# A change to a kernel

A Trainium2 kernel in Tile for eight cores. Each change is traced through the code before it is run; then its result is given, and at the end why.

## The inputs

From the reference program:

~~~python
D_MODEL = 1024
BATCH = 1
SEQ = 128
DEPTH = 2
DEC_BATCH = 1
DEC_SEQ = 1024
PAST_LEN = 128
GRID_W = 64
HEAD_DIM = 64
N_ATT_HEADS = 4
ATT_WIDTH = N_ATT_HEADS * 2 * HEAD_DIM
N_FOURIER_GROUPS = 4
FOURIER_GROUP_DIM = 64
FOURIER_WIDTH = N_FOURIER_GROUPS * FOURIER_GROUP_DIM
N_GMLP_HEADS = 4
GMLP_HEAD_DIM = 64
GMLP_WIDTH = N_GMLP_HEADS * GMLP_HEAD_DIM
CHUNK = 128
MIX_WIDTH = ATT_WIDTH + FOURIER_WIDTH + GMLP_WIDTH
IN_WIDTH = 4 * ATT_WIDTH + 2 * FOURIER_WIDTH + 3 * GMLP_WIDTH
ROPE_THETA = 10000.0
DEEPNORM_ALPHA = (2.0 * DEPTH) ** 0.25
DEEPNORM_BETA = (8.0 * DEPTH) ** -0.25
LN_EPS = 1e-5
RMS_EPS = 1e-5
BLOCK_Q = 128
kernel_name = 'hybrid_diffattn_fnet_gmlp_flow_step'
_drawn_inputs = setup_float32
def setup_float32(seed: int = 0) -> dict:
    key = jax.random.key(0)
    ks = jax.random.split(key, 20)
    f32 = jnp.float32
    def nrm(k, shape, s):
        return jax.random.normal(k, shape, f32) * s
    return {
        'x_prompt': nrm(ks[0], (BATCH, SEQ, D_MODEL), 1.0),
        'x_sample': nrm(ks[1], (DEC_BATCH, DEC_SEQ, D_MODEL), 1.0),
        'c': nrm(ks[2], (DEC_BATCH, D_MODEL), 1.0),
        'cache_k': nrm(ks[3], (DEC_BATCH, DEPTH, N_ATT_HEADS, PAST_LEN, 2 * HEAD_DIM), 1.0),
        'cache_v': nrm(ks[4], (DEC_BATCH, DEPTH, N_ATT_HEADS, PAST_LEN, 2 * HEAD_DIM), 1.0),
        'c_ctx': nrm(ks[5], (D_MODEL,), 1.0),
        'w_ada': nrm(ks[6], (DEPTH, D_MODEL, 3 * D_MODEL), D_MODEL ** -0.5),
        'b_ada': nrm(ks[7], (DEPTH, 3 * D_MODEL), 0.02),
        'w_in': nrm(ks[8], (DEPTH, D_MODEL, IN_WIDTH), D_MODEL ** -0.5),
        'w_out': nrm(ks[9], (DEPTH, MIX_WIDTH, D_MODEL), DEEPNORM_BETA * MIX_WIDTH ** -0.5),
        'lam_q1': nrm(ks[10], (DEPTH, HEAD_DIM), 0.1),
        'lam_k1': nrm(ks[11], (DEPTH, HEAD_DIM), 0.1),
        'lam_q2': nrm(ks[12], (DEPTH, HEAD_DIM), 0.1),
        'lam_k2': nrm(ks[13], (DEPTH, HEAD_DIM), 0.1),
        'subln_w': 1.0 + nrm(ks[14], (DEPTH, 2 * HEAD_DIM), 0.02),
        'fourier_w': nrm(ks[15], (DEPTH, N_FOURIER_GROUPS, FOURIER_GROUP_DIM, FOURIER_GROUP_DIM), FOURIER_GROUP_DIM ** -0.5),
        'gmlp_ws': nrm(ks[16], (DEPTH, N_GMLP_HEADS, CHUNK, CHUNK), CHUNK ** -0.5),
        'gmlp_bs': nrm(ks[17], (DEPTH, N_GMLP_HEADS, CHUNK), 0.02),
        'ln_g': 1.0 + nrm(ks[18], (DEPTH, D_MODEL), 0.02),
        'ln_b': nrm(ks[19], (DEPTH, D_MODEL), 0.02),
    }
def setup_float32(seed=0):
    import zlib
    import numpy as np
    out = dict(_drawn_inputs(seed))
    spreads = {}
    factors = {'cache_k': 6.319,
     'cache_v': 5.984,
     'lam_q1': 8.0,
     'lam_k1': 8.0,
     'lam_q2': 5.034,
     'lam_k2': 4.164,
     'subln_w': 8.0,
     'gmlp_bs': 8.0}
    for name, (base, spread) in spreads.items():
        noise = np.random.default_rng([zlib.crc32(name.encode()), seed]).standard_normal(out[name].shape)
        drawn = base * np.exp(spread * noise) if base else spread * noise
        out[name] = __import__('jax').numpy.asarray(drawn.astype(out[name].dtype))
    for name, factor in factors.items():
        out[name] = (out[name] * factor).astype(out[name].dtype)
    return out
def setup_inputs():
    return {k: jnp.asarray(v).astype(jnp.bfloat16) for k, v in setup_float32(0).items()}
~~~

## The kernel

This version passes the check below. Parts that the changes do not touch are left out, as marked.

~~~python
import math
import numpy as np
import ml_dtypes
import concourse.bass as bass
from concourse import mybir
BF = mybir.dt.bfloat16
F32 = mybir.dt.float32
I32 = mybir.dt.int32
ALU = mybir.AluOpType
ACTF = mybir.ActivationFunctionType
AX = mybir.AxisListType
G8 = [list(range(8))]
SH = ("core_a", "core_b", "hbm")
R = 144
ALPHA = 4.0 ** 0.25
EPS = 1e-5
# ... lines 17 to 23 left out
def _consts():
# ... lines 25 to 34 left out
    per = np.zeros((8, 128, 288 + 2048), np.float64)
# ... lines 36 to 55 left out
def kernel(tc, ins, outs):
    nc = tc.nc
    V, S, T, P, Y = nc.vector, nc.scalar, nc.tensor, nc.gpsimd, nc.sync
# ... lines 59 to 61 left out
    with tc.sbuf_pool(name="w", bufs=1) as W, tc.sbuf_pool(name="a", bufs=1) as A, \
            tc.sbuf_pool(name="t", bufs=1) as B, tc.psum_pool(name="ps", bufs=2) as PS:
        def zt(shape=None, dt=F32):
            return PS.tile(shape or [128, 512], dt, tag="z", name="z")
# ... lines 66 to 72 stand in the diff
            def dep(a, b, why):
                tc.add_manual_dep(a.ins, b.ins.name, mybir.DependencyInfo(mybir.DependencyClass.Sync, mybir.DependencyReason.DATA), reason=why)
            def ld(out, in_, after=None):
                i = Y.dma_start(out=out, in_=in_)
                if len(chain) >= DEPTH:
                    dep(i, chain[-DEPTH], "bounded load queue")
                if after is not None:
                    dep(i, after, "load order")
                chain.append(i)
            vr = A.tile([22, 128], BF, name="vr")
# ... lines 83 to 97 stand in the diff
                if name in "kvqg" and len(name) == 1:
                    pair = "kv" if name in "kv" else "qg"
                    if pair not in win[l]:
                        win[l][pair] = W.tile([128, 8, 1024], BF, name=f"w{pair}{l}", tag=f"w{pair}")
# ... lines 102 to 105 left out
                src = ins["w_in"][l, :, c0:c0 + n].rearrange("(k p) c -> p k c", p=128)
# ... lines 107 to 109 left out
            def load_wout(l):
                t = W.tile([128, 8, 1024], BF, name=f"wout{l}", tag="wout")
                src = ins["w_out"][l].rearrange("(k p) c -> p k c", p=128)
# ... lines 113 to 117 left out
            per = W.tile([128, 288 + 2048], BF, name="per")
            per_src = d_per[bass.ds(pid, 1), :, :].rearrange("a p c -> (a p) c")
            ident = com[:, 0:128]
            perm = com[:, 128:256]
            cosT = per[:, 0:128]
            sinT = per[:, 128:256]
            onesk = W.tile([128, 128], BF, name="onesk")
            V.memset(onesk[:], 1.0 / 1024)
            ones1 = W.tile([128, 128], BF, name="ones1")
# ... lines 127 to 132 stand in the diff
            V.tensor_copy(cT[:], cT_ps[:])
            ce = A.tile([128, 16], F32, name="ce")
            S.activation(ce[:], cT[:, 0:16], ACTF.Tanh, scale=0.5)
            V.tensor_scalar(ce[:], ce[:], 0.5, 0.5, ALU.mult, ALU.add)
            sc = A.tile([128, 2, 8], BF, name="sc")
            V.tensor_mul(sc[:].rearrange("p a b -> p (a b)"), cT[:, 0:16], ce[:])
            def mod_mine(l):
                mp = zt([128, 3, 2])
                for t in range(3):
                    for k in range(8):
                        T.matmul(mp[:, t, :], wada[l][:, k, t * 128:(t + 1) * 128], sc[:, :, k], start=(k == 0), stop=(k == 7))
                mm = A.tile([128, 3, 2], F32, name=f"mm{l}")
                return mm, V.tensor_add(mm[:], mp[:], cT[:, 16 + 3 * l:19 + 3 * l].unsqueeze(2).to_broadcast([128, 3, 2]))
            def gather(dst, src, stream, pattern="R p f -> S p R f"):
                with tc.collective(replica_groups=G8, shared_outs=[dst], sems=1, stream=stream) as cc:
                    (recv,) = cc.sems
                    cc.remote_dma_broadcast_einops(dst, src, remote_sem=recv, repeat=pattern)
                    cc.wait_inc(recv, 16, acquire=[dst])
            modg = [A.tile([128, 8, 6], F32, name=f"modg{l}") for l in range(2)]
            m0, m0i = mod_mine(0)
            gather(modg[0][:], m0[:].rearrange("p a b -> p (a b)"), "m")
            ld(per[:, 0:288], per_src[:, 0:288], m0i)
# ... lines 155 to 166 stand in the diff
            wf = A.tile([128, 2, 2, 128], BF, name="wf")
            V.memset(wf[:], 0.0)
            bsT = W.tile([128, 2, 2, R], BF, name="bsT")
            bsf = A.tile([128, 2, 2, 128], BF, name="bsf")
            def load_cache(l):
                ld(out=ck[:, l], in_=ins["cache_k"][0, l].rearrange("h k d -> k h d"))
                ld(out=cv[:, l], in_=ins["cache_v"][0, l].rearrange("h k d -> k h d"))
            load_cache(0)
            def load_small(l):
                ld(out=gw[:, l], in_=ins["gmlp_ws"][l].rearrange("h p q -> p h q"))
                for half in range(2):
                    ld(
                        out=wf[half * 64:half * 64 + 64, l, :, half * 64:half * 64 + 64],
                        in_=ins["fourier_w"][l].rearrange("(p h) m e -> h m p e", h=2)[half])
                    ld(
                        out=bsf[half * 64:half * 64 + 64, l, :, :],
                        in_=ins["gmlp_bs"][l].rearrange("(p h) q -> h p q", h=2)[half].unsqueeze(0).to_broadcast([64, 2, 128]))
            def load_lnp(l):
                g_ = W.tile([128, 1024], BF, name=f"gR{l}", tag="gR")
                b_ = W.tile([128, 1024], BF, name=f"bR{l}", tag="bR")
                ld(out=g_[:], in_=ins["ln_g"][l:l + 1, :].to_broadcast([128, 1024]))
# ... lines 188 to 252 stand in the diff
                V.tensor_copy(v2T[:], v2p[:])
                ones2 = A.tile([2, 128], F32, name="ones2")
                V.memset(ones2[:], 1.0)
                lp = A.tile([2, 2, 64], F32, name="lp")
# ... lines 257 to 261 left out
                V.tensor_sub(nl[:], ls[:, 1:2], ls[:, 0:1])
                i2 = A.tile([2, 2], F32, name="i2")
                V.tensor_scalar_mul(i2[:], ident[0:2, 0:2], nl[:, 0:1])
                nlp = zt([128, 2])
# ... lines 266 to 271 stand in the diff
            subs = W.tile([128, 2], F32, name="subs")
            lam_init = [0.8 - 0.6 * math.exp(-0.3 * l) for l in range(2)]
            ckT = W.tile([128, 2, 4, 128], BF, name="ckT")
            wsT = W.tile([128, 2, 4, 128], BF, name="wsT")
            wsTo = W.tile([128, 2, 4, 16], BF, name="wsTo")
            cw = W.tile([128, 2, 2, 2, 128], BF, name="cw")
            pidv = V.partition_id()
            def trans4(src, dst):
                pp = zt([128, 4, 128], BF)
                for h in range(4):
                    T.transpose(pp[:, h, :], src[:, h, :], ident)
                V.tensor_copy(dst, pp[:])
            def params_b(l):
                trans4(gw[:, l], wsT[:, l])
                V.tensor_copy(wsTo[:, l], wsT[:, l, :, bass.ds(pidv * 16, 16)])
                V.tensor_copy(bsT[:, l, :, 0:128], bsf[:, l])
                V.tensor_copy(bsT[:, l, :, 128:R], bsf[:, l, :, bass.ds(pidv * 16, 16)])
                pp = zt([128, 2, 2, 128])
                for pr in range(2):
                    for j in range(2):
                        T.matmul(pp[:, pr, j, :], com[:, 256 + j * 128:384 + j * 128], wf[:, l, pr, :], start=True, stop=True)
# ... lines 293 to 298 stand in the diff
                mg = modg[l][:].rearrange("p r (j m) -> p (r j) m", m=2)
                s1 = B.tile([128, 8, 2], F32, tag="s1", name="s1")
                V.tensor_scalar_add(s1[:], mg[:, 8:16, :], 1.0)
# ... lines 302 to 315 stand in the diff
                def rowproj(ps_ap, wt, c0, n):
                    for k in range(8):
                        T.matmul(ps_ap, hT[:, k, 0:128], wt[:, k, c0:c0 + n], start=(k == 0), stop=(k == 7))
                def ctxproj(ps_ap, wt, col):
# ... lines 320 to 337 left out
                kall = W.tile([128, 8, 576], BF, name="kall", tag="kall")
# ... lines 339 to 348 left out
                vall = W.tile([128, 8, 576], BF, name="vall", tag="vall")
# ... lines 350 to 365 left out
                if l == 0:
                    for nme, c0 in RL:
                        load_win(0, nme, c0, 256)
                    load_win(0, "g", 1536, 512)
                    ld(per[:, 288:], per_src[:, 288:])
                    load_small(0)
                    load_wout(0)
                    gR, bR = load_lnp(0)
                    load_wada(1)
                    for nme, c0, n in (("k", 512, 512), ("v", 1024, 512), ("q", 0, 512)):
                        load_win(1, nme, c0, n)
                    load_cache(1)
                    for nme, c0 in RL:
                        load_win(1, nme, c0, 256)
# ... lines 380 to 386 stand in the diff
                rowproj(s[:, 0:256], w["f"], 0, 256)
                rowproj(s[:, 512:768], w["m"], 0, 256)
                for t in range(4):
# ... lines 390 to 394 left out
                fall = W.tile([128, 8, 320], BF, name="fall", tag="fall")
                gather(fall[:], pf[:], "f")
                sg = B.tile([128, 8, R], BF, tag="sg", name="sg")
                uT = B.tile([128, 2, R], BF, tag="uT", name="uT")
                mT = B.tile([128, 8, R], BF, tag="mT", name="mT")
                osb = B.tile([128, 4, 128], BF, tag="osb", name="osb")
                def gate_pair(wt, c0, a):
                    z = zt([128, 2, R])
                    for t in range(2):
                        proj(z[:, t, :], wt, c0 + t * 128)
                    if a is None:
                        S.activation(uT[:], z[:], ACTF.Copy, scale=0.5)
                        return
                    e = B.tile([128, 2, R], F32, tag="th", name="th", bufs=2)
                    S.activation(e[:], z[:], ACTF.Tanh, scale=0.5)
                    V.scalar_tensor_tensor(sg[:, a:a + 2, :], e[:], 1.0, z[:], ALU.add, ALU.mult)
# ... lines 411 to 420 stand in the diff
                    ss = B.tile([128, 1], F32, tag=tag + "_s", name="ss", bufs=2)
                    S.activation(junk[:], o_ps, ACTF.Square, accum_out=ss[:])
                    e_ = B.tile([128, 1], F32, tag=tag + "_e", name="e_", bufs=2)
                    P.tensor_tensor(e_[:], s0[:], s0[:], ALU.mult)
                    P.tensor_scalar(e_[:], e_[:], 128.0 * EPS, ss[:, 0:1], ALU.mult, ALU.add)
                    P.tensor_tensor(e_[:], e_[:], mhalf[:, 0:1], ALU.pow)
                    d = B.tile([128, 128], BF, tag=tag + "_D", name="dr", bufs=4)
                    P.tensor_scalar(d[:], ident, e_[:, 0:1], 1.0, ALU.mult, ALU.mult)
                    return d
                def soft(sv, n, tag, bufs):
# ... lines 431 to 433 left out
                    sm = B.tile([128, 1], F32, tag=tag + "_m", name="sm", bufs=4)
                    S.activation(pe[:], sv, ACTF.Exp, bias=ng[:, 0:1], accum_out=sm[:])
                    return pe, sm
                kcf = B.tile([128, 4, 8, 16], BF, tag="kcf", name="kcf")
# ... lines 438 to 458 stand in the diff
                        z = zt([128, 128])
                        for h in range(4):
                            T.matmul(z[32 * h:32 * h + 32, :], qcp[ms, h, :],
# ... lines 462 to 508 stand in the diff
                        T.matmul(o[:, 0:128], vn[:, h, :], wsT[:, l, h, :], start=True, stop=True)
                        T.matmul(o[:, 128:R], vn[:, 4 + h, :], wsTo[:, l, h, :], start=True, stop=True)
                    gt_ = B.tile([128, 2, R], BF, tag="gt_", name="gt_")
# ... lines 512 to 547 stand in the diff
                    s = st()
                    ms = slice(64 * m, 64 * m + 64)
                    T.matmul(s[:, 1024:1152], qr[ms, h, :], ckT[ms, l, h, :], start=True, stop=True)
# ... lines 551 to 555 left out
                def sexp(a):
                    s, ng, h, m = a
                    pe = B.tile([128, 1152], BF, tag="ls_p", name="pe", bufs=4)
                    sm = B.tile([128, 1], F32, tag="ls_m", name="sm", bufs=4)
                    S.activation(pe[:], s[:, 0:1152], ACTF.Exp, bias=ng[:, 0:1], accum_out=sm[:])
                    probs[h, m] = (pe, sm)
                def blocks(h, d, aT, j0, n, copy):
                    tp = zt([128, 4, 128])
                    for j in range(n):
                        blk = slice((j0 + j) * 128, (j0 + j + 1) * 128)
                        T.matmul(tp[:, j, :], probs[h, 0][0][:, blk], ident, start=True, stop=False)
# ... lines 567 to 573 stand in the diff
                        a0 = smax(h + 1, 0)
                    blocks(h, d, aT, 0, 4, S.copy)
                    if h < 3:
                        sexp(a0)
# ... lines 578 to 596 stand in the diff
                        P.tensor_scalar(gd[:, k, :], ident, mg[:, 16 + k, 0:1], 1.0, ALU.mult, ALU.mult)
                    for i in range(2):
                        gp = zt()
                        T.matmul(gp[:], ones1[:], gd[:, 4 * i:4 * i + 4, :], start=True, stop=True)
# ... lines 601 to 655 stand in the diff
                op = zt([128, 4, 128])
                for h in range(4):
                    T.matmul(op[:, h, :], osb[:, h, :], drs[h][:], start=True, stop=True)
                    if h % 2:
                        V.scalar_tensor_tensor(mT[:, h - 1:h + 1, 0:128], op[:, h - 1:h + 1, :], subs[:, l:l + 1], sg[:, h - 1:h + 1, 0:128], ALU.mult, ALU.mult)
                s = st()
# ... lines 662 to 667 stand in the diff
                    V.tensor_mul(rr[:, sl], s[:, sl], gB[:, sl])
                    V.scalar_tensor_tensor(rr[:, sl], xr[:, sl], ALPHA, rr[:, sl], ALU.mult, ALU.add)
                m, rs = rstd_rows(rr[:], "lnr")
                xn = B.tile([128, 1024], BF, tag="xr", name="xr", bufs=2)
# ... lines 672 to 675 left out
                xr = xn
                store_ctx()
                if l == 0:
                    nrm = norm_rows(xr[:])
# ... lines 680 to 684 left out
~~~

## The check

Each version is built for the chip and then run in the instruction-level simulator with its race detector on. The run must end, and the outputs must be finite and agree with the reference within bounds. A version can fail by a data race, a semaphore race, a deadlock, NaN or inf, wrong values, a read of memory that it has not written, or a refusal by the build. The simulator fills memory that was never written with NaN and refuses most reads of bytes that still belong to an earlier tile. Tile gives a tile its slot at its first write; tiles of one tag take their slots in the order in which the code first writes them, while other ready work may be reordered; a deadlock over slots is found when the kernel is built.

## Change 1, to the kernel above

~~~diff
--- before.py
+++ after.py
@@ -66,7 +66,6 @@
         def st():
             return PS.tile([128, 1536], F32, tag="S", name="S")
         ET = mybir.EngineType
-        S.preload_act_table_set("exp_and_others")
         with tc.manual_schedule(engines={ET.PE, ET.Activation, ET.DVE, ET.SP}):
             DEPTH = 3
             chain = []
@@ -83,15 +82,16 @@
             S.dma_start(out=vr[0:8, :], in_=ins["c"][0, :].rearrange("(a b) -> a b", b=128))
             S.dma_start(out=vr[8:16, :], in_=ins["c_ctx"][:].rearrange("(a b) -> a b", b=128))
             S.dma_start(out=vr[16:22, :], in_=ins["b_ada"][:, :].rearrange("l (a b) -> (l a) b", b=128))
+            S.preload_act_table_set("exp_and_others")
             com = W.tile([128, 512], BF, name="com")
             Y.dma_start(out=com[:], in_=d_common[:, :])
             wada = [W.tile([128, 8, 384], BF, name=f"wada{l}", tag="wada") for l in range(2)]
             def load_wada(l, raw=False):
                 (Y.dma_start if raw else ld)(out=wada[l][:], in_=ins["w_ada"][l].rearrange("(k p) c -> p k c", p=128))
-            load_wada(0, True)
             xr = B.tile([128, 1024], BF, name="xr", tag="xr", bufs=2)
             xc0 = A.tile([16, 1024], BF, name="xc0")
             Y.dma_start(out=xr[:], in_=ins["x_sample"][0])
+            load_wada(0, True)
             Y.dma_start(out=xc0[:], in_=ins["x_prompt"][0])
             win = [{}, {}]
             def load_win(l, name, c0, n, after=None):
@@ -127,6 +127,58 @@
             V.memset(ones1[:], 1.0)
             mhalf = W.tile([128, 16], F32, name="mhalf")
             V.memset(mhalf[:], -0.5)
+            def warm(n):
+                z = zt()
+                for _ in range(n):
+                    T.matmul(z[:], onesk[:], wz[:], start=True, stop=True)
+            wz = W.tile([128, 512], BF, name="wz")
+            V.memset(wz[:], 0.0)
+            warm(8)
+            def rstd_rows(src, name):
+                p = src.shape[0]
+                bs = B.tile([p, 2, 6], F32, tag=name + "_b", name=name + "b")
+                for i in range(2):
+                    V.bn_stats(bs[:, i, :], src[:, 512 * i:512 * i + 512])
+                mv = B.tile([p, 2], F32, tag=name + "_m", name=name + "m")
+                V.bn_aggr(mv[:], bs[:].rearrange("p a b -> p (a b)"))
+                ve = B.tile([p, 1], F32, tag=name + "_v", name=name + "v")
+                V.tensor_scalar_add(ve[:], mv[:, 1:2], EPS)
+                rs = B.tile([p, 1], F32, tag=name + "_r", name=name + "r")
+                P.tensor_tensor(rs[:], ve[:], mhalf[0:p, 0:1], ALU.pow)
+                return mv[:, 0:1], rs[:, 0:1]
+            def norm_rows(src):
+                m, rs = rstd_rows(src, "ln" + str(src.shape[0]))
+                n = B.tile([src.shape[0], 1024], BF, tag="nrm" + str(src.shape[0]), name="nrm")
+                V.tensor_scalar(n[:], src, m, rs, ALU.subtract, ALU.mult)
+                return n
+            def bl(t, n):
+                return t.unsqueeze(2).to_broadcast([t.shape[0], t.shape[1], n])
+            def bm(t, n):
+                return t.unsqueeze(1).to_broadcast([t.shape[0], n, t.shape[1]])
+            def norm_cols(src, out):
+                sq = B.tile([128, 8, 16], BF, tag="csq", name="csq")
+                hi = B.tile([128, 8, 16], BF, tag="chi", name="chi")
+                P.tensor_copy(hi[:], src)
+                P.tensor_tensor(sq[:], src, src, ALU.mult)
+                yield
+                yield
+                ps = zt([128, 2, 16])
+                for i, t in enumerate((hi, sq)):
+                    for k in range(8):
+                        T.matmul(ps[:, i, :], onesk[:], t[:, k, :], start=(k == 0), stop=(k == 7))
+                m = B.tile([128, 2, 16], F32, tag="cm", name="cm")
+                S.copy(m[:], ps[:])
+                v_ = B.tile([128, 16], F32, tag="cv_", name="cv_")
+                P.tensor_tensor(v_[:], m[:, 0, :], m[:, 0, :], ALU.mult)
+                P.tensor_tensor(v_[:], m[:, 1, :], v_[:], ALU.subtract)
+                P.tensor_scalar(v_[:], v_[:], EPS, 1.0, ALU.add, ALU.mult)
+                rs = B.tile([128, 16], F32, tag="crs", name="crs")
+                P.tensor_tensor(rs[:], v_[:], mhalf[:], ALU.pow)
+                t = B.tile([128, 8, 16], F32, tag="ct", name="ct")
+                P.tensor_tensor(t[:], src, bm(m[:, 0, :], 8), ALU.subtract)
+                P.tensor_tensor(t[:], t[:], bm(rs[:], 8), ALU.mult)
+                out.append(t)
+            nrm = norm_rows(xr[:])
             cT_ps = zt([128, 22], BF)
             T.transpose(cT_ps[:], vr[:], ident[0:22, 0:22])
             cT = A.tile([128, 22], F32, name="cT")
@@ -155,12 +207,12 @@
             load_win(0, "v", 1024, 512, after=m0i)
             load_win(0, "q", 0, 512)
             v2 = A.tile([34, 128], BF, name="v2")
-            S.dma_start(out=v2[0:16, :], in_=ins["ln_g"][:, :].rearrange("l (a b) -> (l a) b", b=128))
-            S.dma_start(out=v2[16:32, :], in_=ins["ln_b"][:, :].rearrange("l (a b) -> (l a) b", b=128))
-            S.dma_start(out=v2[32:34, :], in_=ins["subln_w"][:, :])
+            P.dma_start(out=v2[0:16, :], in_=ins["ln_g"][:, :].rearrange("l (a b) -> (l a) b", b=128))
+            P.dma_start(out=v2[16:32, :], in_=ins["ln_b"][:, :].rearrange("l (a b) -> (l a) b", b=128))
+            P.dma_start(out=v2[32:34, :], in_=ins["subln_w"][:, :])
             lamt = A.tile([2, 4, 64], BF, name="lamt")
             for i, n in enumerate(["lam_q1", "lam_k1", "lam_q2", "lam_k2"]):
-                S.dma_start(out=lamt[:, i, :], in_=ins[n][:, :])
+                P.dma_start(out=lamt[:, i, :], in_=ins[n][:, :])
             ck = A.tile([128, 2, 4, 128], BF, name="ck")
             cv = W.tile([128, 2, 4, 128], BF, name="cv")
             gw = A.tile([128, 2, 4, 128], BF, name="gw")
@@ -188,65 +240,17 @@
                 ld(out=b_[:], in_=ins["ln_b"][l:l + 1, :].to_broadcast([128, 1024]))
                 return g_, b_
             RL = (("f", 2048), ("m", 2816), ("gf", 2304), ("u", 2560), ("gm", 3072))
-            def rstd_rows(src, name):
-                p = src.shape[0]
-                bs = B.tile([p, 2, 6], F32, tag=name + "_b", name=name + "b")
-                for i in range(2):
-                    V.bn_stats(bs[:, i, :], src[:, 512 * i:512 * i + 512])
-                mv = B.tile([p, 2], F32, tag=name + "_m", name=name + "m")
-                V.bn_aggr(mv[:], bs[:].rearrange("p a b -> p (a b)"))
-                ve = B.tile([p, 1], F32, tag=name + "_v", name=name + "v")
-                V.tensor_scalar_add(ve[:], mv[:, 1:2], EPS)
-                rs = B.tile([p, 1], F32, tag=name + "_r", name=name + "r")
-                P.tensor_tensor(rs[:], ve[:], mhalf[0:p, 0:1], ALU.pow)
-                return mv[:, 0:1], rs[:, 0:1]
-            def rsqrt(v, n, name):
-                y = B.tile([128, n], F32, tag=name + "_y", name="y")
-                i = B.tile([128, n], I32, tag=name + "_i", name="i")
-                V.tensor_scalar(i[:], v.bitcast(I32), 1, None, ALU.arith_shift_right)
-                V.tensor_scalar(y[:].bitcast(I32), i[:], -1.0, float(0x5F3759DF), ALU.mult, ALU.add)
-                t = B.tile([128, n], F32, tag=name + "_t", name="t")
-                for _ in range(3):
-                    V.tensor_mul(t[:], y[:], y[:])
-                    V.tensor_mul(t[:], t[:], v)
-                    V.tensor_scalar(t[:], t[:], -0.5, 1.5, ALU.mult, ALU.add)
-                    V.tensor_mul(y[:], y[:], t[:])
-                return y
-            def norm_rows(src):
-                m, rs = rstd_rows(src, "ln" + str(src.shape[0]))
-                n = B.tile([src.shape[0], 1024], BF, tag="nrm" + str(src.shape[0]), name="nrm")
-                V.tensor_scalar(n[:], src, m, rs, ALU.subtract, ALU.mult)
-                return n
-            def bl(t, n):
-                return t.unsqueeze(2).to_broadcast([t.shape[0], t.shape[1], n])
-            def bm(t, n):
-                return t.unsqueeze(1).to_broadcast([t.shape[0], n, t.shape[1]])
-            def norm_cols(src):
-                sq = B.tile([128, 8, 16], BF, tag="csq", name="csq")
-                hi = B.tile([128, 8, 16], BF, tag="chi", name="chi")
-                V.tensor_copy(hi[:], src)
-                V.tensor_mul(sq[:], src, src)
-                ps = zt([128, 2, 16])
-                for i, t in enumerate((hi, sq)):
-                    for k in range(8):
-                        T.matmul(ps[:, i, :], onesk[:], t[:, k, :], start=(k == 0), stop=(k == 7))
-                m = B.tile([128, 2, 16], F32, tag="cm", name="cm")
-                V.tensor_copy(m[:], ps[:])
-                v_ = B.tile([128, 16], F32, tag="cv_", name="cv_")
-                V.tensor_mul(v_[:], m[:, 0, :], m[:, 0, :])
-                V.scalar_tensor_tensor(v_[:], m[:, 1, :], EPS, v_[:], ALU.add, ALU.subtract)
-                rs = rsqrt(v_[:], 16, "crs")
-                t = B.tile([128, 8, 16], F32, tag="ct", name="ct")
-                V.tensor_sub(t[:], src, bm(m[:, 0, :], 8))
-                V.tensor_mul(t[:], t[:], bm(rs[:], 8))
-                return t
             xcp = zt([128, 8, 16], BF)
             for k in range(8):
                 T.transpose(xcp[:, k, :], xc0[:, k * 128:(k + 1) * 128], ident[0:16, 0:16])
             xc = B.tile([128, 8, 16], F32, tag="xc", name="xc", bufs=2)
             V.tensor_copy(xc[:], xcp[:])
-            nrm = norm_rows(xr[:])
-            nc0 = norm_cols(xc[:])
+            n16 = norm_rows(xc0[:])
+            xcn_ = zt([128, 8, 16], BF)
+            for k in range(8):
+                T.transpose(xcn_[:, k, :], n16[:, k * 128:(k + 1) * 128], ident[0:16, 0:16])
+            nc0 = B.tile([128, 8, 16], F32, tag="ct", name="ct")
+            V.tensor_copy(nc0[:], xcn_[:])
             def params_a():
                 v2p = zt([128, 34], BF)
                 T.transpose(v2p[:], v2[:], ident[0:34, 0:34])
@@ -266,6 +270,7 @@
                 T.matmul(nlp[:], ones2[:], i2[:], start=True, stop=True)
                 for l in range(2):
                     V.tensor_scalar_add(nlam[:, l:l + 1], nlp[:, l:l + 1], -lam_init[l])
+                    V.tensor_scalar_mul(idL[:, l, :], ident, nlam[:, l:l + 1])
                     V.tensor_scalar_mul(subs[:, l:l + 1], v2T[:, 32 + l:33 + l], (1.0 - lam_init[l]) * 0.5 * math.sqrt(128.0))
             v2T = A.tile([128, 34], F32, name="v2T")
             nlam = W.tile([128, 2], F32, name="nlam")
@@ -293,6 +298,9 @@
                 V.tensor_scalar_mul(cw[:, l], pp[:], 0.5)
             qcp = W.tile([128, 4, 32], BF, name="qcp")
             V.memset(qcp[:], 0.0)
+            idL = W.tile([128, 2, 128], BF, name="idL")
+            params_a()
+            warm(8)
             for l in range(2):
                 w = win[l]
                 lat = l == 1
@@ -302,14 +310,15 @@
                 hT = B.tile([128, 8, R], BF, tag="hT", name="hT")
                 V.tensor_mul(nc0[:], nc0[:], bl(s1[:, :, 1], 16))
                 V.tensor_add(hT[:, :, 128:R], nc0[:], bl(mg[:, 0:8, 1], 16))
-                np_ = zt([128, 8, 128], BF)
+                npb = [zt([128, 4, 128], BF) for _ in range(2)]
                 for k in range(8):
-                    T.transpose(np_[:, k, :], nrm[:, k * 128:(k + 1) * 128], ident)
+                    T.transpose(npb[k % 2][:, k // 2, :], nrm[:, k * 128:(k + 1) * 128], ident)
                 for k in range(8):
+                    src = npb[k % 2][:, k // 2, :]
                     if k % 2 == 0:
-                        V.tensor_scalar(hT[:, k, 0:128], np_[:, k, :], s1[:, k, 0:1], mg[:, k, 0:1], ALU.mult, ALU.add)
+                        V.tensor_scalar(hT[:, k, 0:128], src, s1[:, k, 0:1], mg[:, k, 0:1], ALU.mult, ALU.add)
                     else:
-                        S.activation(hT[:, k, 0:128], np_[:, k, :], ACTF.Identity, bias=mg[:, k, 0:1], scale=s1[:, k, 0:1])
+                        S.activation(hT[:, k, 0:128], src, ACTF.Identity, bias=mg[:, k, 0:1], scale=s1[:, k, 0:1])
                 def proj(ps_ap, wt, col):
                     for k in range(8):
                         T.matmul(ps_ap, wt[:, k, col:col + 128], hT[:, k, :], start=(k == 0), stop=(k == 7))
@@ -380,7 +389,6 @@
                     load_win(1, "g", 1536, 512)
                     load_small(1)
                     trans4(ck[:, 0], ckT[:, 0])
-                    params_a()
                 pf = B.tile([128, 320], BF, tag="pf", name="pf")
                 vm = B.tile([128, 8, 64], BF, tag="vm", name="vm")
                 s = st()
@@ -411,10 +419,8 @@
                 def weights(s0, s1_, tag):
                     r1 = B.tile([128, 1], F32, tag=tag + "_r", name="r1", bufs=2)
                     V.reciprocal(r1[:], s1_[:])
-                    c_ = B.tile([128, 1], F32, tag=tag + "_c", name="c_", bufs=2)
-                    V.scalar_tensor_tensor(c_[:], s0[:], nlam[:, l:l + 1], r1[:], ALU.mult, ALU.mult)
                     d = B.tile([128, 128], BF, tag=tag + "_d", name="d1", bufs=2)
-                    P.tensor_scalar(d[:], ident, c_[:, 0:1], 1.0, ALU.mult, ALU.mult)
+                    V.tensor_scalar(d[:], idL[:, l, :], s0[:, 0:1], r1[:, 0:1], ALU.mult, ALU.mult)
                     return d
                 def rms_diag(o_ps, s0, tag):
                     junk = B.tile([128, 128], BF, tag=tag + "_j", name="junk", bufs=2)
@@ -438,21 +444,19 @@
                 zcf = B.tile([128, 4, 8, 16], BF, tag="zcf", name="zcf")
                 vc = B.tile([128, 512], BF, tag="vc", name="vc")
                 kc = B.tile([128, 4, 128], BF, tag="kc", name="kc")
-                def ctx_keys():
+                def tr4(src):
+                    z = zt([128, 4, 128], BF)
+                    for t in range(4):
+                        T.transpose(z[:, t, :], src[:, t].rearrange("p r i -> p (r i)"), ident)
+                    return z
+                ready = set()
+                def ctx_phases(xc, last):
                     P.tensor_copy(kcf[:], kall[:, :, 512:576].rearrange("p r (t i) -> p t r i", t=4))
                     P.tensor_copy(zcf[:], vall[:, :, 512:576].rearrange("p r (t i) -> p t r i", t=4))
-                    zp = zt([128, 4, 128], BF)
-                    for t in range(4):
-                        T.transpose(zp[:, t, :], zcf[:, t].rearrange("p r i -> p (r i)"), ident)
-                    S.copy(vc[:], zp[:].rearrange("p a b -> p (a b)"))
-                    kp = zt([128, 4, 128], BF)
-                    for h in range(4):
-                        T.transpose(kp[:, h, :], kcf[:, h].rearrange("p r i -> p (r i)"), ident)
-                    S.copy(kc[:], kp[:])
-                def store_ctx():
-                    Y.dma_start(out=outs[3][0, l].rearrange("h k d -> k h d"), in_=vc[:].rearrange("p (h d) -> p h d", h=4))
-                    Y.dma_start(out=outs[2][0, l].rearrange("h k d -> k h d"), in_=kc[:])
-                def ctx_attention():
+                    xa = B.tile([128, 8, 16], F32, tag="xa", name="xa")
+                    P.tensor_scalar(xa[:], xc[:], ALPHA, 0.0, ALU.mult, ALU.add)
+                    yield
+                    yield
                     pr = []
                     for m in range(2):
                         ms = slice(64 * m, 64 * m + 64)
@@ -462,47 +466,116 @@
                                      kcf[ms, h].rearrange("p r i -> p (r i)"), start=True, stop=True,
                                      tile_position=(64 * m, 32 * h))
                         pr.append(soft(z[:], 128, "cs", 2))
+                    yield
+                    S.copy(vc[:], tr4(zcf)[:].rearrange("p a b -> p (a b)"))
                     (p0, s0), (p1, s1_) = pr
                     d = weights(s0, s1_, "cw")
+                    yield
                     b3 = zt()
                     T.matmul(b3[:, 0:128], p0[:], ident, start=True, stop=False)
                     T.matmul(b3[:, 0:128], p1[:], d[:], start=False, stop=True)
                     aTc = B.tile([128, 128], BF, tag="aTc", name="aTc")
-                    V.tensor_copy(aTc[:], b3[:, 0:128])
+                    S.copy(aTc[:], b3[:, 0:128])
+                    S.copy(kc[:], tr4(kcf)[:])
+                    yield
+                    b3 = zt()
                     for h in range(4):
-                        T.matmul(b3[32 * h:32 * h + 32, 128:256], aTc[:, 32 * h:32 * h + 32], vc[:, 128 * h:128 * h + 128],
+                        T.matmul(b3[32 * h:32 * h + 32, 0:128], aTc[:, 32 * h:32 * h + 32], vc[:, 128 * h:128 * h + 128],
                                  start=True, stop=True, tile_position=(0, 32 * h))
                     oc = B.tile([128, 128], BF, tag="oc", name="oc")
-                    V.tensor_copy(oc[:], b3[:, 128:256])
-                    dr = rms_diag(b3[:, 128:256], s0, "cr")
-                    T.matmul(b3[:, 256:384], oc[:], dr[:], start=True, stop=True)
-                    V.scalar_tensor_tensor(mT[:, 0:4, 128:R], b3[:, 256:384].rearrange("p (h i) -> p h i", h=4)[:, :, 0:16],
+                    S.copy(oc[:], b3[:, 0:128])
+                    dr = rms_diag(b3[:, 0:128], s0, "cr")
+                    yield
+                    yield
+                    while "sg" not in ready:
+                        yield
+                    z = zt([128, 128])
+                    T.matmul(z[:], oc[:], dr[:], start=True, stop=True)
+                    V.scalar_tensor_tensor(mT[:, 0:4, 128:R], z[:].rearrange("p (h i) -> p h i", h=4)[:, :, 0:16],
                                            subs[:, l:l + 1], sg[:, 0:4, 128:R], ALU.mult, ALU.mult)
-                def gmlp_fourier():
-                    zp = zt([128, 4, 128], BF)
+                    yield
+                    while "mix" not in ready:
+                        yield
+                    yp = zt([128, 8, 16])
+                    for t in range(8):
+                        for k in range(8):
+                            T.matmul(yp[:, t, :], w["out"][:, k, 128 * t:128 * t + 128], mT[:, k, 128:R], start=(k == 0), stop=(k == 7))
+                    rc = B.tile([128, 8, 16], F32, tag="rc", name="rc")
+                    V.tensor_mul(rc[:], yp[:], bl(mg[:, 16:24, 1], 16))
+                    P.tensor_tensor(rc[:], rc[:], xa[:], ALU.add)
+                    got = []
+                    yield from norm_cols(rc[:], got)
+                    xn = B.tile([128, 8, 16], F32, tag="xc", name="xc", bufs=2)
+                    P.tensor_tensor(xn[:], got[0][:], bl(v2T[:, 8 * l:8 * l + 8], 16), ALU.mult)
+                    P.tensor_tensor(xn[:], xn[:], bl(v2T[:, 16 + 8 * l:24 + 8 * l], 16), ALU.add)
+                    xcn.append(xn)
+                    if not last:
+                        yield from norm_cols(xn[:], xcn)
+                        return
+                    xb = B.tile([128, 8, 16], BF, tag="xb", name="xb")
+                    P.tensor_copy(xb[:], xn[:])
+                    yield
+                    yield
+                    yield
+                    xo2 = zt([16, 8, 128], BF)
+                    for k in range(8):
+                        T.transpose(xo2[:, k, :], xb[:, k, :], ident)
+                    xp_sb = A.tile([16, 1024], BF, name="xp_sb")
+                    S.copy(xp_sb[:], xo2[:].rearrange("p a b -> p (a b)"))
+                    xp_all = W.tile([16, 8, 1024], BF, name="xp_all", tag="wqg")
+                    gather(xp_all[:], xp_sb[:], "p")
+                    Y.dma_start(out=outs[0][0].rearrange("(r p) f -> p r f", p=16), in_=xp_all[:])
+                def store_ctx():
+                    Y.dma_start(out=outs[3][0, l].rearrange("h k d -> k h d"), in_=vc[:].rearrange("p (h d) -> p h d", h=4))
+                    Y.dma_start(out=outs[2][0, l].rearrange("h k d -> k h d"), in_=kc[:])
+                def mix_phases():
                     zf_ = B.tile([128, 4, 8, 16], BF, tag="zfc", name="zfc")
                     P.tensor_copy(zf_[:], fall[:, :, 256:320].rearrange("p r (t i) -> p t r i", t=4))
-                    for t in range(4):
-                        T.transpose(zp[:, t, :], zf_[:, t].rearrange("p r i -> p (r i)"), ident)
+                    yield
+                    yield
+                    zp = tr4(zf_)
                     fc = B.tile([128, 256], BF, tag="fc", name="fc")
-                    V.tensor_copy(fc[:], zp[:, 0:2, :].rearrange("p a b -> p (a b)"))
+                    S.copy(fc[:], zp[:, 0:2, :].rearrange("p a b -> p (a b)"))
                     S.copy(vm[:, 4:8, :].rearrange("p a b -> p (a b)"), zp[:, 2:4, :].rearrange("p a b -> p (a b)"))
+                    vsq = B.tile([128, 8, 64], F32, tag="vsq", name="vsq")
+                    P.tensor_tensor(vsq[:], vm[:], vm[:], ALU.mult)
+                    yield
                     vs = B.tile([128, 8], F32, tag="vs", name="vs")
                     vq = B.tile([128, 8], F32, tag="vq", name="vq")
                     V.reduce_sum(vs[:], vm[:], axis=AX.X)
-                    vsq = B.tile([128, 8, 64], F32, tag="vsq", name="vsq")
-                    P.tensor_tensor(vsq[:], vm[:], vm[:], ALU.mult)
+                    yield
                     V.reduce_sum(vq[:], vsq[:], axis=AX.X)
-                    V.tensor_scalar_mul(vs[:], vs[:], 1.0 / 64)
-                    V.tensor_scalar(vq[:], vq[:], 1.0 / 64, EPS, ALU.mult, ALU.add)
                     vt = B.tile([128, 8], F32, tag="vt", name="vt")
-                    V.tensor_mul(vt[:], vs[:], vs[:])
-                    V.tensor_sub(vt[:], vq[:], vt[:])
-                    vt = rsqrt(vt[:], 8, "vrs")
+                    P.tensor_scalar(vs[:], vs[:], 1.0 / 64, 0.0, ALU.mult, ALU.add)
+                    P.tensor_scalar(vq[:], vq[:], 1.0 / 64, EPS, ALU.mult, ALU.add)
+                    P.tensor_tensor(vt[:], vs[:], vs[:], ALU.mult)
+                    P.tensor_tensor(vt[:], vq[:], vt[:], ALU.subtract)
+                    P.tensor_tensor(vt[:], vt[:], mhalf[:, 0:8], ALU.pow)
                     vn = B.tile([128, 8, 64], BF, tag="vn", name="vn")
                     vd = B.tile([128, 8, 64], F32, tag="vsq", name="vd")
                     P.tensor_tensor(vd[:], vm[:], bl(vs[:], 64), ALU.subtract)
                     P.tensor_tensor(vn[:], vd[:], bl(vt[:], 64), ALU.mult)
+                    yield
+                    s = zt()
+                    for b in range(2):
+                        for j in range(8):
+                            T.matmul(s[:, 256 * b:256 * b + 256], fall[:, j, 128 * b:128 * b + 128],
+                                     per[:, 288 + 256 * j:544 + 256 * j], start=(j == 0), stop=(j == 7))
+                    zf = B.tile([128, 2, 2, R], BF, tag="zf", name="zf")
+                    S.copy(zf[:, :, :, 0:128], s[:, 0:512].rearrange("p (a b c) -> p a b c", a=2, b=2))
+                    yield
+                    s2 = zt([128, 64])
+                    for b in range(2):
+                        T.matmul(s2[:, 32 * b:32 * b + 32], fc[:, 128 * b:128 * b + 128], per[:, 256:288], start=True, stop=True)
+                    V.tensor_copy(zf[:, :, :, 128:R], s2[:].rearrange("p (a b c) -> p a b c", a=2, b=2))
+                    yield
+                    fp = zt([128, 2, R])
+                    for b in range(2):
+                        for j in range(2):
+                            T.matmul(fp[:, b, :], cw[:, l, b, j, :], zf[:, b, j, :], start=(j == 0), stop=(j == 1))
+                    V.tensor_mul(mT[:, 4:6, :], fp[:], sg[:, 4:6, :])
+                    yield
+                    yield
                     sp = zt([128, 2, R])
                     for h in range(4):
                         o = sp[64 * (h % 2):64 * (h % 2) + 64, h // 2, :]
@@ -512,36 +585,9 @@
                     V.tensor_add(gt_[:], sp[:], bsT[:, l])
                     P.tensor_tensor(gt_[:], gt_[:], uT[:], ALU.mult)
                     P.tensor_tensor(mT[:, 6:8, :], gt_[:], sg[:, 6:8, :], ALU.mult)
-                    s = zt()
-                    for b in range(2):
-                        for j in range(8):
-                            T.matmul(s[:, 256 * b:256 * b + 256], fall[:, j, 128 * b:128 * b + 128],
-                                     per[:, 288 + 256 * j:544 + 256 * j], start=(j == 0), stop=(j == 7))
-                    s2 = zt([128, 64])
-                    for b in range(2):
-                        T.matmul(s2[:, 32 * b:32 * b + 32], fc[:, 128 * b:128 * b + 128], per[:, 256:288], start=True, stop=True)
-                    zf = B.tile([128, 2, 2, R], BF, tag="zf", name="zf")
-                    S.copy(zf[:, :, :, 0:128], s[:, 0:512].rearrange("p (a b c) -> p a b c", a=2, b=2))
-                    V.tensor_copy(zf[:, :, :, 128:R], s2[:].rearrange("p (a b c) -> p a b c", a=2, b=2))
-                    fp = zt([128, 2, R])
-                    for b in range(2):
-                        for j in range(2):
-                            T.matmul(fp[:, b, :], cw[:, l, b, j, :], zf[:, b, j, :], start=(j == 0), stop=(j == 1))
-                    V.tensor_mul(mT[:, 4:6, :], fp[:], sg[:, 4:6, :])
-                def ctx_out(xc):
-                    yp = zt([128, 8, 16])
-                    for t in range(8):
-                        for k in range(8):
-                            T.matmul(yp[:, t, :], w["out"][:, k, 128 * t:128 * t + 128], mT[:, k, 128:R], start=(k == 0), stop=(k == 7))
-                    rc = B.tile([128, 8, 16], F32, tag="rc", name="rc")
-                    V.tensor_mul(rc[:], yp[:], bl(mg[:, 16:24, 1], 16))
-                    V.scalar_tensor_tensor(rc[:].rearrange("p a b -> p (a b)"), xc[:].rearrange("p a b -> p (a b)"), ALPHA,
-                                           rc[:].rearrange("p a b -> p (a b)"), ALU.mult, ALU.add)
-                    n = norm_cols(rc[:])
-                    xn = B.tile([128, 8, 16], F32, tag="xc", name="xc", bufs=2)
-                    V.tensor_mul(xn[:], n[:], bl(v2T[:, 8 * l:8 * l + 8], 16))
-                    V.tensor_add(xn[:], xn[:], bl(v2T[:, 16 + 8 * l:24 + 8 * l], 16))
-                    return xn
+                    yield
+                    yield
+                    ready.add("mix")
                 probs = {}
                 drs = []
                 def smax(h, m):
@@ -567,7 +613,18 @@
                         T.matmul(tp[:, j, :], probs[h, 1][0][:, blk], d[:], start=False, stop=True)
                     copy(aT[:, j0:j0 + n, :], tp[:, 0:n, :])
                     return tp
-                def step(h, fill1=(), fill2=()):
+                queue = []
+                def fill(n=1):
+                    for _ in range(n):
+                        while queue:
+                            g = queue.pop(0)
+                            if next(g, "end") != "end":
+                                queue.append(g)
+                                break
+                def drain():
+                    while queue:
+                        fill()
+                def step(h, n=1):
                     d = weights(probs[h, 0][1], probs[h, 1][1], "lw")
                     aT = B.tile([128, 9, 128], BF, tag="aT", name="aT", bufs=2)
                     if h < 3:
@@ -578,19 +635,17 @@
                     blocks(h, d, aT, 4, 4, V.tensor_copy)
                     if h < 3:
                         a1 = smax(h + 1, 1)
+                    fill(n)
                     tp = blocks(h, d, aT, 8, 1, S.copy)
-                    for f in fill1:
-                        f()
                     o = tp[:, 1, :]
                     for j in range(9):
                         rhs = vall[:, j, 128 * h:128 * h + 128] if j < 8 else cv[:, l, h, :]
                         T.matmul(o, aT[:, j, :], rhs, start=(j == 0), stop=(j == 8))
+                    if h < 3:
+                        sexp(a1)
                     V.tensor_copy(osb[:, h, :], o)
                     drs.append(rms_diag(o, probs[h, 0][1], "lr"))
-                    if h < 3:
-                        sexp(a1)
-                    for f in fill2:
-                        f()
+                    fill(n)
                 def gate_row():
                     gd = B.tile([128, 8, 128], BF, tag="gd", name="gd")
                     for k in range(8):
@@ -601,55 +656,44 @@
                         S.copy(gB[:, 512 * i:512 * i + 512], gp[:])
                 gB = B.tile([128, 1024], BF, tag="gB", name="gB")
                 xcn = []
-                def ctx_tail():
-                    xcn.append(ctx_out(xc))
-                    if l == 0:
-                        xcn.append(norm_cols(xcn[0][:]))
-                    else:
-                        xb = B.tile([128, 8, 16], BF, tag="xb", name="xb")
-                        V.tensor_copy(xb[:], xcn[0][:])
-                        xo2 = zt([16, 8, 128], BF)
-                        for k in range(8):
-                            T.transpose(xo2[:, k, :], xb[:, k, :], ident)
-                        xp_sb = A.tile([16, 1024], BF, name="xp_sb")
-                        V.tensor_copy(xp_sb[:], xo2[:].rearrange("p a b -> p (a b)"))
-                        xp_all = W.tile([16, 8, 1024], BF, name="xp_all", tag="wqg")
-                        gather(xp_all[:], xp_sb[:], "p")
-                        Y.dma_start(out=outs[0][0].rearrange("(r p) f -> p r f", p=16), in_=xp_all[:])
-                def gates_a():
-                    gate_pair(w["gf"], 0, 4)
-                    gate_pair(w["u"], 0, None)
-                def gates_b():
-                    gate_pair(w["gm"], 0, 6)
-                    gate_pair(w["g"], 0, 0)
-                def gates_c():
-                    gate_pair(w["g"], 256, 2)
-                def mods():
-                    if l == 0:
-                        m1, _ = mod_mine(1)
-                        gather(modg[1][:], m1[:].rearrange("p a b -> p (a b)"), "m")
-                        trans4(ck[:, 1], ckT[:, 1])
+                def gate_phases():
+                    for args in ((w["gf"], 0, 4), (w["u"], 0, None), (w["gm"], 0, 6), (w["g"], 0, 0), (w["g"], 256, 2)):
+                        gate_pair(*args)
+                        yield
+                    ready.add("sg")
+                def prep_phases():
+                    params_b(0)
+                    yield
+                    trans4(ck[:, 1], ckT[:, 1])
+                    yield
+                    m1, _ = mod_mine(1)
+                    gather(modg[1][:], m1[:].rearrange("p a b -> p (a b)"), "m")
+                    yield
+                    params_b(1)
+                def row_phases():
+                    gate_row()
+                    yield
                 if l == 1:
-                    gates_a()
-                    gates_b()
-                    gates_c()
+                    for _ in gate_phases():
+                        pass
                 a0 = smax(0, 0)
                 sexp(a0)
                 a1 = smax(0, 1)
                 sexp(a1)
                 if l == 0:
-                    gates_a()
-                    gate_row()
-                    step(0, [], [gates_b])
-                    step(1, [], [lambda: params_b(0), gates_c, ctx_keys, gmlp_fourier])
-                    step(2, [], [ctx_attention, ctx_tail, mods, lambda: params_b(1)])
-                    step(3)
+                    queue += [gate_phases(), ctx_phases(xc, False), prep_phases(), mix_phases(), row_phases()]
+                    fill(4)
+                    step(0, 6)
+                    step(1, 6)
+                    step(2, 6)
+                    step(3, 3)
                 else:
-                    gate_row()
-                    step(0, [], [ctx_keys, gmlp_fourier])
-                    step(1, [], [ctx_attention])
-                    step(2, [], [ctx_tail])
-                    step(3)
+                    queue += [ctx_phases(xc, True), mix_phases(), row_phases()]
+                    step(0, 5)
+                    step(1, 5)
+                    step(2, 5)
+                    step(3, 3)
+                drain()
                 xc = xcn[0]
                 if l == 0:
                     nc0 = xcn[1]
@@ -662,6 +706,8 @@
                 for i in range(2):
                     for n_, k in enumerate((4, 5, 6, 7, 0, 1, 2, 3)):
                         T.matmul(s[:, 512 * i:512 * i + 512], mT[:, k, 0:128], w["out"][:, k, 512 * i:512 * i + 512], start=(n_ == 0), stop=(n_ == 7))
+                if l == 0:
+                    warm(22)
                 rr = B.tile([128, 1024], F32, tag="rr", name="rr")
                 for i in range(2):
                     sl = slice(512 * i, 512 * i + 512)
~~~

### Trace

1. Hunks in diff order.
 - `preload_act_table_set` moves after three ACT loads.
 - The SP load of `xr` goes ahead of `load_wada(0, True)`.
 - `warm`, `wz`, `rstd_rows`, `norm_rows` and a generator `norm_cols` are defined early, and `nrm` is computed early.
 - The `v2` and `lamt` loads move from the ACT queue to the Pool queue.
 - `rsqrt` goes; `nc0` for layer 0 now comes from `norm_rows(xc0[:])` plus transposes.
 - `idL` is added, and `params_a()` moves ahead of the layer loop.
 - `np_` becomes two PSUM tiles `npb`.
 - `weights` uses `idL`.
 - The context, mixing, gating and preparation work becomes generators, advanced round-robin by `fill`. Tags touched include `z`, `ct`, `xa`, `vsq`, `xc`, `wqg`.
 - `step(h, n)` calls `fill(n)` twice; `drain()` follows; `warm(22)` is added in layer 0.

2. Early names. `wz` is assigned and memset before the first `warm(8)`, and `onesk` is memset above that. `mhalf` is set before `rstd_rows` runs. `idL`, `subs`, `nlam` and `v2T` are all allocated above the moved `params_a()`. `ident` comes from `com`, loaded on SP first. `lamt` and `v2` are written by Pool-queue DMAs above `params_a()`. Every new name has a writer before its first read.

3. Operand legality. Does any Pool instruction touch PSUM, which the Trainium skill's PSUM page forbids? In `norm_cols`, `src` is `rc` or `xn` in SBUF, and `m` is filled by `S.copy(m[:], ps[:])` before Pool reads it. `vsq` comes from `vm`, `xa` from `xc`, and `vt` from `vs` and `vq`, all SBUF. `rc` is made by `V.tensor_mul(rc[:], yp[:], ...)` on Vector first. Legal.

4. PSUM slots. Tag `z` has two one-bank slots and `S` two three-bank slots, 8 banks. Is a `z` tile held across a yield? `tr4(zcf)` is copied in the same phase; `b3` is now allocated anew after the yield; `ps` in `norm_cols` is read by `S.copy` with no yield between. In `step`, `tp` is made after the first `fill(n)` and last read by `rms_diag` before the second. `a1`'s `S` tile spans a fill, but no generator calls `st()`. `npb` fills both `z` slots and is drained before `proj`. No cycle here.

5. SBUF tags across phases. `ct`: layer 0's `nc0` is last read when `hT` is made, and each `norm_cols` result is consumed before the next is written. `vsq` and `vd` share one slot, but `V.reduce_sum(vq[:], vsq[:])` precedes `vd`. `xc` has two slots for three tiles, the first long dead by layer 1. These close.

6. Round-robin order in layer 0. The queue is gate, ctx, prep, mix, row. `fill(4)` runs gate 1 (`gf`), ctx 1, prep 1 (`params_b(0)`) and mix 1. `step(0, 6)`, first fill: row 1, gate 2 (`u`), ctx 2, prep 2 (`trans4(ck[:, 1], ckT[:, 1])`), mix 2, row end, which falls through to gate 3 (`gm`). Gates 4 and 5, `(w["g"], 0, 0)` and `(w["g"], 256, 2)`, run in later fills. Reads by mix of `sg[:, 4:6]` come after gate 1, and of `uT` and `sg[:, 6:8]` after gates 2 and 3, since mix's last phases are well down its list.

7. What must hold for prep 2? It reads `ck[:, 1]`, written by `load_cache(1)`. That load is issued on `Y` through `ld`, in this order: `load_wada(1)`, then `load_win(1, ...)` for k, v, q, then `load_cache(1)`, then the `RL` windows, g and `load_small(1)`. `ET.SP` is in `manual_schedule(engines={ET.PE, ET.Activation, ET.DVE, ET.SP})`, so SP keeps code order and `load_cache(1)` stands behind the q load.

8. What does the layer-1 q load wait for? `pair = "kv" if name in "kv" else "qg"` puts q and g into one tile, `W.tile([128, 8, 1024], BF, name=f"w{pair}{l}", tag=f"w{pair}")`, in pool `w` with `bufs=1`. Layer 1's `wqg` tile therefore needs layer 0's `wqg` tile released, which waits for all its accessors. The last are the PE matmuls of `gate_pair(w["g"], 256, 2)`, gate 5. The lines that build `w["g"]` are left out in part, but the printed condition covers the name g.

9. Could PE reach gate 5 first? PE is also in the manual schedule. The four transposes of `trans4(ck[:, 1], ...)` stand in PE's stream in the first fill of step 0; the matmuls for gates 4 and 5 stand after them. The cycle is: PE transpose of `ck[:, 1]` waits for `load_cache(1)`; that stands behind the SP load of layer-1 q; that waits for the release of `wqg0`; that waits for the gate 5 matmuls; those stand behind the transpose on PE.

10. Was this order safe before? The old `mods()`, holding the same `trans4(ck[:, 1], ...)`, ran in `step(2, ...)`, after `gates_b` in step 0 and `gates_c` in step 1. So `wqg0` was released first. The change reverses this. `mod_mine(1)` alone is harmless, because `load_wada(1)` precedes the q load. `params_b(1)`, behind `load_small(1)`, is prep 4 and also sits before gate 5: each gets one turn per round, gate 5 in the round after prep 4's or near it, so it may add a second path, but step 9 suffices.

11. Generator waits. `while "sg" not in ready` ends after gate 5, and in layer 1 gates are run whole after `ready = set()`. `"mix"` is added by `mix_phases`. The Python loops end, so the trace itself completes and the scheduler meets the cycle.

12. Weighing. No unwritten read, illegal operand or PSUM hold was found. The space total cannot be formed from the printed lines, and the growth is small. The slot cycle of step 9 follows from fixed orders on PE and SP and does not depend on timing. The forecast is a deadlock over the `wqg` slot, found when the kernel is built.

Verdict before the run: it deadlocks (chance of passing: 4 in 100).

### Result

The version deadlocked.

~~~text
concourse.bass_interp.DeadlockException: Deadlock detected!
Tile kall_1463 (needed by I-1464, InstRemoteDMABroadcastHostgenTriggerAnt from kernel.py::199) is waiting for a slot of tag 'kall' (without tag= or offset=, a tile's tag is its name) of pool 'w' (bufs=1); all of that tag's slots are held by kall_366.
Tile vall_1512 (needed by I-1513, InstRemoteDMABroadcastHostgenTriggerAnt from kernel.py::199) is waiting for a slot of tag 'vall' (without tag= or offset=, a tile's tag is its name) of pool 'w' (bufs=1); all of that tag's slots are held by vall_416.
Tile fall_1616 (needed by I-1617, InstRemoteDMABroadcastHostgenTriggerAnt from kernel.py::199) is waiting for a slot of tag 'fall' (without tag= or offset=, a tile's tag is its name) of pool 'w' (bufs=1); all of that tag's slots are held by fall_582.
Tile wqg1_500 (needed by I-501, InstDMACopy from kernel.py::75) is waiting for a slot of tag 'wqg' of pool 'w' (bufs=1); all of that tag's slots are held by wqg0_202.
If the tiles on a line above must be live at the same time, raise bufs= for their tag or give some of them another tag.
Core 0, ins I-502, InstDMACopy from kernel.py::75 deadlocked waiting for instruction I-501, InstDMACopy from kernel.py::75 to start in instruction I-502
Core 0, ins I-503, InstDMACopy from kernel.py::75 deadlocked waiting for instruction I-502, InstDMACopy from kernel.py::75 to start in instruction I-503
Core 0, ins I-510, InstDMACopy from kernel.py::75 deadlocked waiting for instruction I-508, InstDMACopy from kernels/tile_own_54fe8b1b
~~~

## Trying a fix

Step 9 found it: wqg1_500, needed by I-501, is the layer-1 q load; wqg0_202 is the tile gate 5 reads; I-502 and I-503 queue behind. Both `trans4(ck[:, 1], ckT[:, 1])` and step 10's `params_b(1)` must follow gate 5.

~~~diff
--- before.py
+++ after.py
@@ -665,4 +665,6 @@
                     params_b(0)
                     yield
+                    while "sg" not in ready:
+                        yield
                     trans4(ck[:, 1], ckT[:, 1])
                     yield
~~~

With "sg" added only after gate 5, PE reaches the last `wqg0` matmul before anything that needs `load_cache(1)` or `load_small(1)`. `params_b(0)` stays ahead, so mixing keeps its weights, and `gate_phases` never waits for preparation, so `drain()` ends. No tile or byte is added. The remaining risk is a fault the deadlock hid: a race, a left-out load, or values changed by the new `idL` and norm arithmetic. These look less likely than a pass. Chance of passing: 83 in 100.

The patched version passed the check.

The run confirms that holding back the preparation removes the deadlock and that no hidden fault fails the check; the patched version was not run on a chip. The patch cures the fault. It gives up the early place of `trans4(ck[:, 1], ...)` and `params_b(1)`, and also holds back `mod_mine(1)` and its gather, which step 10 calls harmless. The two calls must follow gate 5 only while the SP order stays as it is: another place for a fix is that order, with both loads ahead of the layer-1 q load. `wqg1_500` is the tile, not the load.

## Why change 1 failed

A load whose tile waits for a held slot holds up every later load on an engine kept in code order, so nothing on PE that stands before the old tile's last reader may need one of those later loads. Here that follows from `manual_schedule` and the one slot that `bufs=1` gives tag `wqg`. Before the change, `mods` and `params_b(1)` ran in step 2, after `gates_c` in step 1, which protected the same load order.

On a chip. The build stops while the instructions are being ordered, so no program exists and nothing reaches a chip.

The trace in hindsight. The forecast of a deadlock was right, and steps 7, 8 and 9 decided it.

Step 10 left open whether `params_b(1)` "may add a second path". A recount settles it: `params_b(1)` runs in the last turn of step 0's second `fill(6)`, while gate 5 runs in the first turn of step 1's first fill. The path through `load_small(1)` is therefore certain, and the patch closes it too, since the wait stands ahead of both reads. Step 8 rested partly on left-out lines for `w["g"]`; the message and the passing run agree with its reading that q and g share a tile.

The passes given in steps 2 to 5 are consistent with the patched version passing.

To carry over. When work is interleaved differently on an engine kept in code order, check for each moved read whether its load stands on its queue behind a load whose tile waits for a held slot, and whether a reader of the tile that holds the slot now comes after the moved read on the same engine.
